# A change to a kernel

A Trainium2 kernel in raw Bass. Each change is traced through the code before it is run; then its result is given, and at the end why.

## The inputs

From the reference program:

~~~python
D_MODEL = 1024
BATCH = 1
SEQ = 256
DEPTH = 2
CHUNK = 64
HEAD_DIM = 64
SWA_HEADS = 8
SWA_KV_HEADS = 2
SWA_GROUP = SWA_HEADS // SWA_KV_HEADS
SWA_WINDOW = 128
SWA_WIN_CHUNKS = (SWA_WINDOW + CHUNK - 1) // CHUNK
RWKV_HEADS = 4
RWKV_W_RANK = 64
RWKV_A_RANK = 64
RWKV_G_RANK = 128
RWKV_GN_EPS = 64e-5
FOX_HEADS = 4
FOX_BLOCK = 128
DSA_HEADS = 4
IDX_HEADS = 4
IDX_DIM = 64
DSA_TOPK_MAX = 256
DSA_BLOCK = 128
D_FF = 2816
N_EXPERTS = 8
TOP_K = 2
D_FF_EXPERT = 1408
N_DENSE = (DEPTH + 1) // 2
N_MOE = DEPTH // 2
N_BRANCHES = 4
DN_ALPHA = (2 * DEPTH) ** 0.25
DN_BETA = (8 * DEPTH) ** -0.25
LN_EPS = 1e-5
ATTN_SCALE = HEAD_DIM ** -0.5
IDX_SCALE = IDX_DIM ** -0.5
IDX_W_SCALE = IDX_HEADS ** -0.5
SWA_Q = SWA_HEADS * HEAD_DIM
SWA_KV = SWA_KV_HEADS * HEAD_DIM
RWKV_W = RWKV_HEADS * HEAD_DIM
FOX_W = FOX_HEADS * HEAD_DIM
DSA_W = DSA_HEADS * HEAD_DIM
MIX_WIDTHS = (SWA_Q, RWKV_W, FOX_W, DSA_W)
MIX_WIDTH = SWA_Q + RWKV_W + FOX_W + DSA_W
D_IN = sum(IN_GROUPS)
def setup_inputs(seed=0):
    out = dict(first_inputs(seed))
    for name, value in second_inputs(seed + 1).items():
        if name != "x":
            out[name + "_2"] = value
    return out
def setup_inputs(seed=0):
    import zlib
    import numpy as np
    out = dict(_drawn_inputs(seed))
    spreads = {}
    factors = {'swa_sinks': 8.0,
     'rwkv_w_up': 8.0,
     'rwkv_a0': 7.995,
     'rwkv_k_k': 8.0,
     'rwkv_k_a': 3.975,
     'rwkv_gn_g': 4.98,
     'rwkv_gn_b': 7.933,
     'gate_bias': 3.769,
     'router_b': 4.769,
     'b_mod_2': 2.89,
     'norm_mix_2': 8.0,
     'moba_q_norm_2': 8.0,
     'moba_k_norm_2': 8.0,
     'moba_out_norm_2': 8.0,
     'diff_q_norm_2': 8.0,
     'diff_k_norm_2': 8.0,
     'diff_lambda_2': 4.545,
     'diff_subln_2': 8.0,
     'norm_ffn_2': 7.114}
    for name, (base, spread) in spreads.items():
        noise = np.random.default_rng([zlib.crc32(name.encode()), seed]).standard_normal(out[name].shape)
        drawn = base * np.exp(spread * noise) if base else spread * noise
        out[name] = __import__('jax').numpy.asarray(drawn.astype(out[name].dtype))
    for name, factor in factors.items():
        out[name] = (out[name] * factor).astype(out[name].dtype)
    return out
~~~

## The kernel

This version passes the check below. Parts that the changes do not touch are left out, as marked.

~~~python
from contextlib import ExitStack, contextmanager
import math
import numpy as np
import concourse.bass as bass
from concourse import mybir
F32 = mybir.dt.float32
U32 = mybir.dt.uint32
I32 = mybir.dt.int32
ALU = mybir.AluOpType
ACT = mybir.ActivationFunctionType
AX = mybir.AxisListType.X
P = 128
# ... lines 13 to 95 left out
        before = dict(self.count)
# ... lines 97 to 108 left out
def build(nc, a, out, known):
    with ExitStack() as ctx:
        S = Signals(nc, ctx, known)
# ... lines 112 to 145 left out
        psum = ctx.enter_context(nc.psum_tensor("psum", [P, 8, 512], F32))
# ... lines 147 to 207 left out
        number, before = view(WIDE), view(P)
# ... lines 209 to 378 left out
        def _(sp):
# ... lines 380 to 396 left out
            for seg, l in segments:
# ... lines 398 to 400 left out
                elif seg == "moe":
# ... lines 402 to 426 left out
                    del order[:]
# ... lines 428 to 550 left out
        def _(act):
# ... lines 552 to 854 left out
                act.wait_ge(*ready("pe_job", "xt", which, l, t, 1))
                for k in range(4, KT):
                    step(act.activation(xT[:, k, t * P:t * P + P], psum[:, 3, (k - 4) * P:(k - 4) * P + P],
                                        ACT.Identity, scale=modcol[:, l, 8 + 24 * i + k:9 + 24 * i + k],
                                        bias=modcol[:, l, 24 * i + k:24 * i + k + 1]), "modulated", which, l, t, k)
            def keep_rows(l):
                for i in range(2):
                    act.wait_ge(*ready("pe_job", "spread", l, i))
                    step(act.copy(grow[:, i, :], psum[:, 4 + 2 * i:6 + 2 * i, :].rearrange("p b f -> p (b f)")),
                         "grow", l, i)
            def square_heads(l, n):
                i = ORDER2[n]
                act.wait_ge(*ready("pe_job", "in2", l, i))
                q = QK.index(i)
                if q >= 2:
                    act.wait_ge(*ready("dve", "headsum", l, QK[q - 2]))
                step(act.activation(tsq[:, q % 2, :], psum[:, n % 2, :], ACT.Square, scale=HD ** -0.5), "sq", l, i)
            def head_roots(l, n):
                i = ORDER2[n]
                b = QK.index(i) % 2
                act.wait_ge(*ready("dve", "headsum", l, i))
                step(act.activation(ri8[:, b], ss8[:, b], ACT.Ln, bias=eps[:, 2:3]), "headlog", l, i)
                act.wait_ge(*ready("act", "headlog", l, i))
                step(act.activation(ri8[:, b], ri8[:, b], ACT.Exp, scale=-0.5), "headroot", l, i)
            def keep_heads(l, n):
                i = ORDER2[n]
                q = HEADS2.index(i)
                act.wait_ge(*ready("pe_job", "qt", l, i))
                step(act.activation(qT[:, 2 * q:2 * q + 2, :], psum[:, 2, :].rearrange("p (a b) -> p a b", a=2),
                                    ACT.Copy, scale=prm(l, ("moba_q", "moba_k", "diff_q", "diff_k")[q // 2])),
                     "qt", l, i)
            def keep_values(l, n):
                i = ORDER2[n]
                v0 = 256 * V2.index(i)
                act.wait_ge(*ready("pe_job", "in2", l, i))
                step(act.copy(vtm[:, :, v0:v0 + 256], psum[:, n % 2, :].rearrange("p (t b) -> p t b", t=2)),
                     "values", l, i)
            def exp2(l, p):
                act.wait_ge(*ready("dve", "nm2", l, p))
                if p >= 4:
                    act.wait_ge(*ready("dve", "om", l, p - 4))
                for qt, (k0, nk) in enumerate(KEYS):
                    for h in range(2):
                        s = Sm2[:, p % 4, h, k0:k0 + nk]
                        step(act.activation(s, s, ACT.Exp, bias=nm[:, p % 2, qt, h:h + 1],
                                            accum_out=den4[:, p % 4, qt, h:h + 1]), "exp2", l, p)
            def keep_probs(l, p):
                act.wait_ge(*ready("pe_job", "pt2", l, p))
                if p >= 2:
                    act.wait_ge(*ready("pe_job", "o2", l, p - 2))
                nh = 2 if p < 4 else 1
                step(act.copy(PT2[:, p % 2, 0:nh, :], psum[:, 6:6 + nh, 0:PACK]), "pt2", l, p)
            def square_outs(l, p):
                act.wait_ge(*ready("pe_job", "o2", l, p))
                if p >= 2:
                    act.wait_ge(*ready("dve", "outsum", l, p - 2))
                step(act.activation(usq[:, p % 2, :], psum[:, 3, 256 * (p % 2):256 * (p % 2) + 256], ACT.Square),
                     "usq", l, p)
            def out_roots(l, p):
                m, d = (4, HD) if p < 4 else (2, P)
                act.wait_ge(*ready("dve", "outsum", l, p))
                step(act.activation(ro4[:, p % 2, 0:m], os4[:, p % 2, 0:m], ACT.Ln, scale=1.0 / d), "outlog", l, p)
                act.wait_ge(*ready("act", "outlog", l, p))
                step(act.activation(ro4[:, p % 2, 0:m], ro4[:, p % 2, 0:m], ACT.Exp, scale=-0.5), "outroot", l, p)
            def keep_outs(l, p):
                act.wait_ge(*ready("pe_job", "ot2", l, p))
                step(act.activation(oT8[:, p, :], psum[:, 2, 0:SEQ], ACT.Copy,
                                    scale=prm(l, "moba_out" if p < 4 else "diff_sub")), "oT2", l, p)
            for l in range(DEPTH):
                if l == 0:
                    warm_roots("ln2", 1)
                    norm_root(0, "ln2", 1)
                    row_sum("mix", l, 0)
                    norm_root(1, "ln2", 1)
                    modulate("mix", l, 0)
                    row_sum("mix", l, 1)
                else:
                    warm_roots("mix", l)
                    row_sum("mix", l, 0)
                    modulate("mix", l, 0)
# ... lines 935 to 941 stand in the diff
                    act.wait_ge(*ready("pool", "tables", 0))
                square_heads(l, 0)
# ... lines 944 to 949 stand in the diff
                head_roots(l, 3)
                keep_heads(l, 1)
                square_heads(l, 4)
                head_roots(l, 4)
                keep_heads(l, 3)
                exp2(l, 0)
                keep_heads(l, 4)
                keep_values(l, 5)
                keep_probs(l, 0)
                exp2(l, 1)
                square_heads(l, 6)
                head_roots(l, 6)
                square_outs(l, 0)
                keep_probs(l, 1)
                out_roots(l, 0)
                exp2(l, 2)
# ... lines 966 to 981 stand in the diff
                keep_outs(l, 2)
                square_outs(l, 3)
                exp2(l, 4)
                out_roots(l, 3)
                square_heads(l, 10)
                keep_heads(l, 9)
                keep_probs(l, 4)
                head_roots(l, 10)
                keep_outs(l, 3)
                exp2(l, 5)
                keep_values(l, 11)
                keep_heads(l, 10)
                square_outs(l, 4)
                keep_probs(l, 5)
                out_roots(l, 4)
                keep_outs(l, 4)
                square_outs(l, 5)
                exp2(l, 6)
                out_roots(l, 5)
                keep_probs(l, 6)
                keep_outs(l, 5)
                exp2(l, 7)
                keep_probs(l, 7)
                square_outs(l, 6)
                out_roots(l, 6)
                keep_outs(l, 6)
                square_outs(l, 7)
                out_roots(l, 7)
                keep_outs(l, 7)
                warm_roots("ffn", l)
                row_sum("ffn", l, 0)
                modulate("ffn", l, 0)
                row_sum("ffn", l, 1)
                modulate("ffn", l, 1)
                feed_forward("ffn2", l)
        @block.tensor
        def _(pe):
            barrier = barrier_of(pe)
            take = slot_of()
            def job(ins, *key):
                ins.then_inc(*made("pe_job", *key))
            def unit(*key):
                slot = take()
                pe.wait_ge(*ready("slot%d" % slot, "unit", *key))
                return ring[:, slot, :]
            def used(*key):
                S.also("pe_job", "unit", *key)
            def keep_clock(bank, n):
                for _ in range(n):
                    pe.matmul(psum[:, bank, 0:P], ident[:], ident[:], start=True, stop=True)
            def turn(src, tag, t, made_by=None):
                if made_by is not None:
                    pe.wait_ge(*ready("dve", *made_by, t))
                for k in range(KT):
                    ins = pe.transpose(psum[:, 2 * t + k // 4, (k % 4) * P:(k % 4) * P + P],
                                       src[:, t, k * P:k * P + P], ident[:])
                    if k % 4 == 3:
                        job(ins, "xt", *tag, t, k // 4)
            def turn_scaled(which, l, t):
                pe.wait_ge(*ready("dve", "diag", which, l, t))
                if which == "mix" and t == 1:
                    pe.wait_ge(*ready("dve", "mod_ready", l))
                for k in range(KT):
                    ins = pe.matmul(psum[:, 2 + k // 4, (k % 4) * P:(k % 4) * P + P],
                                    x[:, t, k * P:k * P + P], diag[:, t, :], start=True, stop=True)
                    if k % 4 == 3:
                        job(ins, "xt", which, l, t, k // 4)
            def copied(tag, t):
                def wait(k):
                    if k % 4 == 0:
                        pe.wait_ge(*ready("act", "xt", *tag, t, k // 4))
                return range(KT), wait
            def modulated(which, l, t):
                def wait(k):
                    pe.wait_ge(*ready("dve" if k < 4 else "act", "modulated", which, l, t, k))
                return (0, 4, 1, 5, 2, 6, 3, 7), wait
            def arrived(order, wait, n):
                for k in order:
                    if n == 0:
                        wait(k)
# ... lines 1062 to 1074 left out
            def spread(l):
                pe.wait_ge(*ready("pool", "g_diag", l))
                if l == 0:
                    keep_clock(3, 6)
# ... lines 1079 to 1192 left out
            def experts():
                pe.wait_ge(*ready("pool", "numbers"))
                keep_clock(0, 8)
# ... lines 1196 to 1203 left out
                keep_clock(0, 18)
# ... lines 1205 to 1423 left out
            def project(l, n):
                i = ORDER2[n]
                if n >= 2:
                    old = ORDER2[n - 2]
                    pe.wait_ge(*(ready("act", "values", l, old) if old in V2 else ready("dve", "normed", l, old)))
                w = unit("in2", l, i)
                for t in range(NT):
                    ins = token_tile(psum[:, n % 2, t * 256:t * 256 + 256], w, 0, 256, t)
                job(ins, "in2", l, i)
                used("in2", l, i)
            def turn_heads(l, n):
# ... lines 1435 to 1437 left out
                if turned_last:
                    pe.wait_ge(*ready("act", *turned_last[0]))
# ... lines 1440 to 1444 left out
                turned_last[:] = [("qt", l, i)]
            def turn_outs(l, p):
                pe.wait_ge(*ready("dve", "om", l, p))
                pe.wait_ge(*ready("act", *turned_last[0]))
                for t in range(NT):
                    ins = pe.transpose(psum[:, 2, t * P:t * P + P], om[:, p, t, :], ident[:])
                job(ins, "ot2", l, p)
                turned_last[:] = [("oT2", l, p)]
            turned_last = []
            def scores2(l, p):
                q, k = (qT[:, p, :], qT[:, 4 + p, :]) if p < 4 else (qT[:, 4 + p, :], qT[:, 8 + p, :])
                pe.wait_ge(*ready("act", "qt", l, (2, 2, 3, 3, 8, 8, 9, 9)[p]))
                if p >= 1:
                    pe.wait_ge(*ready("dve", "sm2", l, p - 1))
                else:
                    pe.wait_ge(*ready("act", "grow", l, 1))
                for h in range(2):
                    for qt, (k0, nk) in enumerate(KEYS):
                        ins = pe.matmul(psum[:, 4 + h, k0:k0 + nk], q[hb(h), qt * P:qt * P + P], k[hb(h), 0:nk],
                                        start=True, stop=True)
                job(ins, "s2", l, p)
            def turn_probs2(l, p):
                pe.wait_ge(*(ready("act", "exp2", l, p) if p < 4 else ready("dve", "p2", l, p)))
                if p >= 1:
                    pe.wait_ge(*ready("act", "pt2", l, p - 1))
                for h in range(2 if p < 4 else 1):
                    for o in range(0, PACK, P):
                        ins = pe.transpose(psum[:, 6 + h, o:o + P], Sm2[:, p % 4, h, o:o + P], ident[:])
                job(ins, "pt2", l, p)
            def weigh2(l, p):
                pe.wait_ge(*ready("act", "pt2", l, p))
                pe.wait_ge(*ready("act", "values", l, V2[p // 2]))
                if p >= 2:
                    pe.wait_ge(*ready("dve", "om", l, p - 2))
                for qt, (k0, nk) in enumerate(KEYS):
                    for h in range(2 if p < 4 else 1):
                        n = HD if p < 4 else P
                        o = 256 * (p % 2) + qt * P + h * HD
                        for k in range(qt + 1):
                            ins = pe.matmul(psum[:, 3, o:o + n], PT2[:, p % 2, h, k0 + k * P:k0 + k * P + P],
                                            vtm[:, k, P * p + h * HD:P * p + h * HD + n],
                                            start=(k == 0), stop=(k == qt))
                job(ins, "o2", l, p)
# ... lines 1488 to 1508 left out
            for l in range(DEPTH):
                if l == 0:
                    pe.wait_ge(*ready("pool", "ident"))
                    keep_clock(7, 6)
# ... lines 1513 to 1547 left out
                if l == 1:
                    keep_clock(7, 14)
# ... lines 1550 to 1657 left out
                        job(ins, "Znew", l, c)
                    if c >= 1:
                        pe.wait_ge(*ready("act", "y", l, c - 1))
                    for h in range(4):
                        ct, r_ = h // 2, hb(h)
                        m, dst = 2 * c + ct, psum[r_, 2, ct * CH:ct * CH + CH]
                        if c > 0:
                            pe.matmul(dst, Z[r_, z, ct, :], KR[r_, ct, c, 1, :], start=True, stop=False)
                        pe.matmul(dst, SA[r_, c % 2, ct, :], AB[r_, m, 1, :], start=(c == 0), stop=False)
                        ins = pe.matmul(dst, tokV[r_, m, :], GR[r_, m, 1, :], start=False, stop=True)
                    job(ins, "Y", l, c)
                pe.wait_ge(*ready("act", "y", l, NC - 1))
                ins = pe.matmul(psum[:, 4, :], block_ones[:], yv[:], start=True, stop=True)
                job(ins, "mean", l)
                pe.wait_ge(*ready("dve", "y_sq", l))
                ins = pe.matmul(psum[:, 5, :], block_ones[:], sq[:], start=True, stop=True)
                job(ins, "var", l)
                fill(l, G[9], (6,))
                barrier()
                fill_in.clear()
                for t in range(NT):
                    ins = pe.transpose(psum[0:4, 2, t * P:t * P + P], forget[:, t, :], ident[:])
                job(ins, "forget", l)
                for qt in range(NT):
                    nk = P * (qt + 1)
                    for h2 in range(2):
                        for h in range(2):
                            ins = pe.matmul(psum[:, 6 - 2 * qt + h, h2 * 256:h2 * 256 + nk],
                                            dsa_qi[hb(h), h2, qt * P:qt * P + P], dsa_ki[hb(h), 0:nk],
                                            start=True, stop=True)
                    job(ins, "idx", l, qt)
                fill(l, in_attention(l), (0, 1))
                for b in (0, 1):
                    if b in fill_in:
                        pe.wait_ge(*ready("act", "filled", l, fill_in[b]))
                attention(l)
                barrier()
                fill_in.clear()
                fill(l, G[8], (0, 1))
                pe.wait_ge(*ready("wb", l))
                for c in range(KT):
                    if c >= 2:
                        pe.wait_ge(*ready("dve", "prod", l, c - 2))
                    for b in range(4):
                        rows_of = (range(0, 4), range(4, 6), range(6, 8), range(8, 10))[b]
                        dst = psum[:, 4 + 2 * (c % 2) + b // 2, (b % 2) * 256:(b % 2) * 256 + 256]
                        for k in rows_of:
                            ins = pe.matmul(dst, (wb_first[:, k] if k < 7 else wb_last[:, k - 7])[:, c * P:c * P + P], oT[:, k, :],
                                            start=(k == rows_of[0]), stop=(k == rows_of[-1]))
                    job(ins, "branch", l, c)
                out_rows(l)
                def normalised(t):
                    turn(x, ("f1", l), t, ("ln", "ln1", l))
                    return copied(("f1", l), t)
                if l == 0:
                    dense(("ffn1", 0), normalised)
                else:
                    for t in range(NT):
                        if t == 1:
                            keep_clock(7, 5)
                        order, wait = normalised(t)
                        for k in arrived(order, wait, 0):
                            ins = pe.matmul(psum[:, 4 + t, 0:N_EXP], xT[:, k, t * P:t * P + P], router[:, k, :],
                                            start=(k == 0), stop=(k == KT - 1))
                        job(ins, "router", t)
                    pe.wait_ge(*ready("dve", "router_logits", NT - 1))
                    experts()
            for l in range(DEPTH):
                if l == 0:
                    spread(0)
                else:
                    turn_mod(1, 1)
                first = []
                for t in range(NT):
                    turn_scaled("mix", l, t)
                    order, wait = modulated("mix", l, t)
                    for n in range(2):
                        if t == 0:
                            first.append(unit("in2", l, ORDER2[n]))
                        ins = token_tile(psum[:, n, t * 256:t * 256 + 256], first[n], 0, 256, t, arrived(order, wait, n))
# ... lines 1738 to 1748 stand in the diff
                project(l, 4)
                turn_heads(l, 3)
                scores2(l, 0)
                project(l, 5)
                turn_heads(l, 4)
                turn_probs2(l, 0)
                scores2(l, 1)
                project(l, 6)
                weigh2(l, 0)
                turn_probs2(l, 1)
# ... lines 1759 to 1773 stand in the diff
                scores2(l, 4)
                project(l, 10)
                turn_heads(l, 9)
                turn_probs2(l, 4)
                turn_outs(l, 3)
                scores2(l, 5)
                project(l, 11)
                turn_heads(l, 10)
                weigh2(l, 4)
                turn_probs2(l, 5)
                join(l, 0, 0)
                join(l, 0, 1)
                scores2(l, 6)
                turn_outs(l, 4)
                weigh2(l, 5)
                join(l, 0, 2)
                join(l, 0, 3)
                scores2(l, 7)
                turn_probs2(l, 6)
                turn_outs(l, 5)
                join(l, 0, 4)
                join(l, 0, 5)
                join(l, 1, 0)
                turn_probs2(l, 7)
                weigh2(l, 6)
                join(l, 1, 1)
                join(l, 1, 2)
                turn_outs(l, 6)
                weigh2(l, 7)
                join(l, 1, 3)
                join(l, 0, 6)
                turn_outs(l, 7)
                join(l, 1, 4)
                join(l, 0, 7)
                join(l, 1, 5)
                join(l, 1, 6)
                join(l, 1, 7)
                def gated(t):
                    turn_scaled("ffn", l, t)
                    return modulated("ffn", l, t)
                dense(("ffn2", l), gated)
        @block.vector
        def _(dve):
            barrier = barrier_of(dve)
            def step(ins, *key):
                ins.then_inc(*made("dve", *key))
                dve.wait_ge(S.sem("dve"), S.count["dve"])
            def xstep(ins, *key):
                ins.then_inc(*made("x_dve", *key))
                value = S.count["x_dve"] + S.credit("x_dve")
                dve.wait_ge(S.sem("x_dve"), S.turn * (known.per_turn["x_dve"] if known else 1) + value)
            def free(ins, *key):
                ins.then_inc(*made("dve", *key))
            def two(v):
                return v.rearrange("p (a b) -> p a b", a=2)
            def norm_sums(src, t, *key):
                for h in range(2):
                    free(dve.bn_stats(stat[:, t, h, :], src[:, t, h * 512:h * 512 + 512]))
                dve.wait_ge(S.sem("dve"), S.count["dve"])
                norm_sum(t, *key)
            def norm_sum(t, *key):
                step(dve.bn_aggr(mv[:, t, :], stat[:, t, :, :].rearrange("p h s -> p (h s)")), "var", *key, t)
            def norm_rows(src, t, *key):
                centred(src, t, *key)
                norm_scaled(t, *key)
            def centred(src, t, *key):
                dve.wait_ge(*ready("act", "sd", *key, t))
                step(dve.reciprocal(rs[:, t:t + 1], sd[:, t:t + 1]))
                step(dve.scalar_tensor_tensor(out=x[:, t, :], in0=src[:, t, :], scalar=mv[:, t, 0:1],
                                              in1=rows[:, 0, :], op0=ALU.subtract, op1=ALU.mult))
            def norm_scaled(t, *key):
                step(dve.scalar_tensor_tensor(out=x[:, t, :], in0=x[:, t, :], scalar=rs[:, t:t + 1],
                                              in1=rows[:, 1, :], op0=ALU.mult, op1=ALU.add), "ln", *key, t)
            def mod_columns(l, bank):
                dve.wait_ge(*ready("pe_job", "mod_columns", l))
                step(dve.tensor_tensor(modcol[:, l, :], psum[:, bank, 0:48], prm(l, "b_mod", 0, 48), ALU.add))
                for i, name in enumerate(("norm_mix", "norm_ffn")):
                    sc = modcol[:, l, 8 + 24 * i:16 + 24 * i]
                    step(dve.scalar_tensor_tensor(out=sc, in0=sc, scalar=1.0, in1=prm(l, name, 0, 8), op0=ALU.add,
                                                  op1=ALU.mult), "mod_ready", l)
# ... lines 1854 to 2498 left out
~~~

## The check

Each version is built for the chip and then run in the instruction-level simulator with its race detector on. The run must end, and the outputs must be finite and agree with the reference within bounds. A version can fail by a data race, a semaphore race, a deadlock, NaN or inf, wrong values, a read of memory that it has not written, or a refusal by the build. The simulator fills memory that was never written with NaN and refuses most reads of bytes that still belong to an earlier tile.

## Change 1, to the kernel above

~~~diff
--- before.py
+++ after.py
@@ -935,7 +935,8 @@
                     row_sum("mix", l, 1)
                 modulate("mix", l, 1)
                 act.preload_act_table_set("natural_log_exp_and_others")
-                keep_rows(l)
+                if l == 0:
+                    keep_rows(l)
                 act.wait_ge(*ready("dve", "lam_sums", l))
                 step(act.activation(lam[:, 2:4], lam[:, 0:2], ACT.Exp), "lam", l)
                 if l == 0:
@@ -944,6 +945,8 @@
                 head_roots(l, 0)
                 square_heads(l, 1)
                 head_roots(l, 1)
+                if l == 1:
+                    keep_rows(l)
                 keep_heads(l, 0)
                 keep_values(l, 2)
                 square_heads(l, 3)
@@ -966,16 +969,16 @@
                 square_heads(l, 7)
                 head_roots(l, 7)
                 keep_heads(l, 6)
+                keep_probs(l, 2)
                 keep_outs(l, 0)
                 square_outs(l, 1)
-                keep_probs(l, 2)
                 out_roots(l, 1)
                 exp2(l, 3)
                 keep_values(l, 8)
                 keep_heads(l, 7)
+                keep_probs(l, 3)
                 keep_outs(l, 1)
                 square_outs(l, 2)
-                keep_probs(l, 3)
                 out_roots(l, 2)
                 square_heads(l, 9)
                 head_roots(l, 9)
@@ -1738,11 +1741,12 @@
                         if t == 1:
                             job(ins, "in2", l, ORDER2[n])
                             used("in2", l, ORDER2[n])
+                del turned_last[:]
+                if l == 1:
+                    keep_clock(3, 6)
+                project(l, 2)
                 if l == 1:
                     spread(1)
-                    keep_clock(3, 14)
-                del turned_last[:]
-                project(l, 2)
                 turn_heads(l, 0)
                 project(l, 3)
                 turn_heads(l, 1)
@@ -1759,15 +1763,15 @@
                 scores2(l, 2)
                 project(l, 7)
                 turn_heads(l, 6)
+                turn_probs2(l, 2)
+                scores2(l, 3)
                 turn_outs(l, 0)
                 weigh2(l, 1)
-                turn_probs2(l, 2)
-                scores2(l, 3)
                 project(l, 8)
                 turn_heads(l, 7)
+                turn_probs2(l, 3)
                 turn_outs(l, 1)
                 weigh2(l, 2)
-                turn_probs2(l, 3)
                 project(l, 9)
                 turn_outs(l, 2)
                 weigh2(l, 3)
~~~

### Trace

1. Hunks in order.
 - ACT, layer head: `keep_rows(l)` stays put for l=0. For l=1 it moves behind `head_roots(l, 1)`; it reads PSUM banks 4-7 and writes `grow`.
 - ACT, middle: `keep_probs(l, 2)` goes ahead of `keep_outs(l, 0)`/`square_outs(l, 1)`, and `keep_probs(l, 3)` ahead of `keep_outs(l, 1)`/`square_outs(l, 2)`. These touch banks 6, 7, 2, 3, `PT2`, `oT8` and `usq`.
 - PE, layer head: `del turned_last[:]` comes first. For l=1, `keep_clock(3, 6)` replaces `keep_clock(3, 14)` and precedes `project(l, 2)`; `spread(1)` follows it.
 - PE, middle: `turn_probs2(2)` and `scores2(3)` go ahead of `turn_outs(0)`/`weigh2(1)`, and `turn_probs2(3)` ahead of `turn_outs(1)`/`weigh2(2)`.

2. Does `keep_clock(3, 6)`, no longer behind spread's `g_diag` wait, overwrite bank 3 while it is read? `turn_scaled` puts k=4..7 in bank 3, and ACT reads it in `modulate`. For t=1, n=0, `arrived` calls `wait(k)` on all eight k, so PE has passed `ready("act", ..., "modulated", ..., 7)` before the clock matmuls. The next printed bank 3 user is `weigh2(0)`, also on PE; the Trainium skill's tensor-engine page says matmuls complete in program order. No overlap.

3. Can l=1 lock at the head? ACT runs square 0, roots 0, square 1, roots 1, then waits for `"spread", 1, i`. PE runs `project(2)` first, which waits for ORDER2[0] to be `normed`. That needs roots 0, which ACT issues before `keep_rows`. Then comes `spread(1)`, waiting on pool `g_diag`, already required earlier in the old order. `project(3)` needs ORDER2[1] normed, hence roots 1, also ahead of `keep_rows`. `turn_heads(0)` comes right after `spread(1)`, before `project(3)`, and ACT `keep_heads(0)` follows it. The chain runs forward. The DVE and pool lines are left out.

4. Are banks 4-7 safe with the later copy? PE's next printed writer of banks 4/5 is `scores2(0)`, with `ready("act", "grow", l, 1)`; that is the second copy, so both halves have been read. Banks 6/7 are next written by `turn_probs2(0)`, behind `exp2(0)`, which depends on those scores. `project(2)` and `project(3)` use banks 0 and 1. The later write of `grow` only moves away from layer 0's readers. Layer 1's readers are left out; its key is unchanged.

5. `turned_last` is emptied before `project`, which never reads it. `turn_heads(0)` still sees an empty list. Bank 2 had its DVE `modulated` waits in step 2's loop.

6. First middle block, PE: `scores2(2)`, `project(7)`, `turn_heads(6)`, `turn_probs2(2)`, `scores2(3)`, `turn_outs(0)`, `weigh2(1)`. ACT: `exp2(2)`, square/roots 7, `keep_heads(6)`, `keep_probs(2)`, `keep_outs(0)`, `square_outs(1)`.
 - `turn_probs2(2)` needs `exp2(2)` and `pt2(1)`, both earlier on ACT.
 - `keep_probs(2)` needs PE `pt2(2)` and `o2(0)`; `weigh2(0)` is earlier on PE, so `PT2[:, 0]` is free.
 - `scores2(3)` needs DVE `sm2(2)`. Could that sit behind `om(1)` on DVE? `om(1)` depends on `outroot(1)`, issued by ACT after `exp2(2)`, which itself needs `nm2(2)`; the old order already excluded such a cycle.
 - `turn_outs(0)` needs `om(0)` and `qt(6)`; `keep_heads(6)` precedes `keep_probs(2)`.

7. Does bank 3 collide now? The PSUM page of the Trainium skill makes accesses by two engines to one bank and quadrant an error even at other columns. `weigh2(1)` writes columns 256-511 while columns 0-255 hold p=0. `turn_outs(0)` still stands before it and waits for `om(0)`; likewise `turn_outs(1)` before `weigh2(2)`. Had they been swapped this would fail, but the pairs kept their order.

8. Second block: `project(8)`, `turn_heads(7)`, `turn_probs2(3)`, `turn_outs(1)`, `weigh2(2)`. ACT: `out_roots(1)`, `exp2(3)`, `keep_values(8)`, `keep_heads(7)`, `keep_probs(3)`, `keep_outs(1)`, `square_outs(2)`.
 - `out_roots(1)` needs `o2(1)`, from `weigh2(1)` before this block.
 - `turn_probs2(3)` needs `exp2(3)` and `pt2(2)`, both ahead.
 - `keep_probs(3)` needs `o2(1)`, freeing `PT2[:, 1]`.
 - `turn_outs(1)` needs `qt(7)`, ahead on ACT. `weigh2(2)` needs `pt2(2)`, `om(0)` and values of V2[1], all earlier. `weigh2(3)` finds `pt2(3)` ready.

9. Scores buffers: `scores2(3)` rewrites banks 4/5 only after `sm2(2)`. `turn_probs2(3)` rewrites banks 6/7 only after `pt2(2)`. Both waits sit inside the moved functions and travel with them.

10. No fault was found. The riskiest new access is `spread(1)`'s banks 4-7 copied out late, closed by the `"grow", l, 1` wait in `scores2(0)`. The remaining doubt is the unseen DVE and pool order. The forecast is a pass.

Verdict before the run: it passes the check (chance of passing: 87 in 100).

### Result

The version passed the check. It also gave the right result on a Trainium2 chip.

## Why change 1 passed

A near version failed with a data race:

~~~text
PsumBankConflict: PSUM bank conflict (core 0): DVE READ(psum) and the earlier PE WRITE(psum) both use PSUM bank 3, partitions 0-31, and nothing orders them: the earlier instruction is PE instruction #6281 and engine DVE is only synchronized with PE instructions through #6257.
Prior Instruction I-10651 :  PE Matmult out=[dt.float32@psum_set+1920:[[4096, 128], [1, 64]]] in=[dt.float32@arena_set+16564:[[27700, 128], [1, 64]], dt.float32@arena_set+7680:[[27700, 128], [1, 128]]] start_tensor_calc=False stop_tensor_calc=True tile_size=(128, 128) tile_position=(0, 0) 
[cut]
~~~

From that version to this one:

~~~diff
--- before.py
+++ after.py
@@ -970,14 +970,14 @@
                 head_roots(l, 7)
                 keep_heads(l, 6)
-                square_outs(l, 1)
                 keep_probs(l, 2)
                 keep_outs(l, 0)
+                square_outs(l, 1)
                 out_roots(l, 1)
                 exp2(l, 3)
                 keep_values(l, 8)
                 keep_heads(l, 7)
+                keep_probs(l, 3)
                 keep_outs(l, 1)
                 square_outs(l, 2)
-                keep_probs(l, 3)
                 out_roots(l, 2)
                 square_heads(l, 9)
@@ -1764,13 +1764,13 @@
                 project(l, 7)
                 turn_heads(l, 6)
-                weigh2(l, 1)
                 turn_probs2(l, 2)
                 scores2(l, 3)
                 turn_outs(l, 0)
+                weigh2(l, 1)
                 project(l, 8)
                 turn_heads(l, 7)
+                turn_probs2(l, 3)
+                turn_outs(l, 1)
                 weigh2(l, 2)
-                turn_outs(l, 1)
-                turn_probs2(l, 3)
                 project(l, 9)
                 turn_outs(l, 2)
~~~

The place that could most easily have broken is PSUM bank 3, which holds the outputs of even and odd `p` in different columns. For p=1, `weigh2` has no wait on DVE's previous read: its own guard is `if p >= 2`, on `om` of p-2. Here `turn_outs(l, 0)` stands ahead of `weigh2(l, 1)` on the same queue and begins with `pe.wait_ge(*ready("dve", "om", l, p))`, so PE reaches the writes only after `om` of p=0. Likewise `turn_outs(l, 1)` precedes `weigh2(l, 2)`.

The near version put `weigh2(l, 1)` ahead of `turn_outs(l, 0)`. Its message names a PE write at element 1920 = 3*512 + 384, 64 wide, with start False and stop True. That is `o` = 256 + 128 with h=0, qt=1, k=1, so p is odd and below 4. Since `weigh2(l, 3)` follows `turn_outs(l, 2)` in both versions, p=1 is meant. The DVE read is likely the one that makes `om` of p=0; those lines are left out.

The rule is in the PSUM skill page and the message: two engines on one bank and quadrant need an order, even at disjoint columns.

The near version also had `weigh2(l, 2)` ahead of `turn_outs(l, 1)`; the message does not show whether that pair conflicts too.

The trace in hindsight. Step 7 decided it: it named columns 256-511 against 0-255 and the `om` wait inside `turn_outs`, and said a swap would fail, which the near run confirms for p=1. Step 10 names the late `grow` copy as the riskiest access, while the near run shows bank 3 was the tighter place; step 7 had closed that too. Steps 3 and 6 rest partly on left-out lines: the DVE and pool order, and `om` needing `outroot`. The passing runs settle that doubt for this version, in the simulator and on a chip. Recounted and right: `PT2` slots freed by `o2` of p-2, banks 4-7 guarded by the `grow` wait, and banks 4/5 and 6/7 by `sm2` and `pt2`.

To carry over. When matmul jobs are moved past transposes on the PE queue, check whether a wait inside the passed call was the only thing holding back a write to a PSUM bank that another engine still reads at other columns. Here `weigh2` guards only p-2, so the p-1 reader is covered by `turn_outs` standing first.
